# A change to a kernel

A Trainium2 kernel in Tile for eight cores. Each change is traced through the code before it is run; then its result is given, and at the end why.

## The inputs

From the reference program:

~~~python
D_MODEL = 1024
BATCH = 1
SEQ = 512
DEPTH = 2
CHUNK = 64
Q_BLOCK = 128
N_MIXERS = 2
N_RET_LAYERS = (DEPTH + 1) // 2
N_DIFF_LAYERS = DEPTH // 2
MIX_WIDTH = D_MODEL
MEM_LEN = 256
MEM_HEADS = 4
MEM_HEAD_DIM = 64
MEM_WIDTH = MEM_HEADS * MEM_HEAD_DIM
MAIN_WIDTH = MIX_WIDTH - MEM_WIDTH
RET_HEADS = 6
RET_V_DIM = MAIN_WIDTH // RET_HEADS
RET_QK_DIM = RET_V_DIM // 2
DIFF_HEADS = 6
DIFF_HEAD_DIM = MAIN_WIDTH // (2 * DIFF_HEADS)
DIFF_V_DIM = 2 * DIFF_HEAD_DIM
IN_WIDTH = 3 * MAIN_WIDTH + MEM_WIDTH
FFN_DIM = -(-8 * D_MODEL // (3 * 256)) * 256
EPS = 1e-6
kernel_name = 'hybrid_retention_diffattn_block'
_drawn_inputs = setup_float32
def setup_float32(seed: int = 0) -> dict:
    key = jax.random.key(0)
    ks = jax.random.split(key, 24)
    n = jax.random.normal
    f = jnp.float32
    def gain(k, shape):
        return 1.0 + 0.02 * n(k, shape, f)
    return {
        'x': n(ks[0], (BATCH, SEQ, D_MODEL), f),
        'mem': n(ks[1], (BATCH, MEM_LEN, D_MODEL), f),
        'attn_norm_w': gain(ks[2], (DEPTH, D_MODEL)),
        'w_in': n(ks[3], (DEPTH, D_MODEL, IN_WIDTH), f) * D_MODEL ** -0.5,
        'w_out': n(ks[4], (DEPTH, MIX_WIDTH, D_MODEL), f) * MIX_WIDTH ** -0.5,
        'mem_norm_w': gain(ks[5], (D_MODEL,)),
        'w_mem_kv': n(ks[6], (DEPTH, D_MODEL, 2 * MEM_WIDTH), f) * D_MODEL ** -0.5,
        'mem_q_norm_w': gain(ks[7], (DEPTH, MEM_HEAD_DIM)),
        'mem_k_norm_w': gain(ks[8], (DEPTH, MEM_HEAD_DIM)),
        'ret_gn_w': gain(ks[9], (N_RET_LAYERS, RET_HEADS, RET_V_DIM)),
        'diff_q_norm_w': gain(ks[10], (N_DIFF_LAYERS, DIFF_HEAD_DIM)),
        'diff_k_norm_w': gain(ks[11], (N_DIFF_LAYERS, DIFF_HEAD_DIM)),
        'diff_lambda_q1': 0.1 * n(ks[12], (N_DIFF_LAYERS, DIFF_HEAD_DIM), f),
        'diff_lambda_k1': 0.1 * n(ks[13], (N_DIFF_LAYERS, DIFF_HEAD_DIM), f),
        'diff_lambda_q2': 0.1 * n(ks[14], (N_DIFF_LAYERS, DIFF_HEAD_DIM), f),
        'diff_lambda_k2': 0.1 * n(ks[15], (N_DIFF_LAYERS, DIFF_HEAD_DIM), f),
        'diff_subln_w': gain(ks[16], (N_DIFF_LAYERS, DIFF_V_DIM)),
        'ffn_norm_w': gain(ks[17], (DEPTH, D_MODEL)),
        'w_gate_up': n(ks[18], (DEPTH, D_MODEL, 2 * FFN_DIM), f) * D_MODEL ** -0.5,
        'w_down': n(ks[19], (DEPTH, FFN_DIM, D_MODEL), f) * FFN_DIM ** -0.5,
    }
def setup_float32(seed=0):
    import zlib
    import numpy as np
    out = dict(_drawn_inputs(seed))
    spreads = {}
    factors = {'mem_norm_w': 8.0,
     'mem_q_norm_w': 8.0,
     'mem_k_norm_w': 8.0,
     'ret_gn_w': 4.634,
     'diff_q_norm_w': 5.833,
     'diff_k_norm_w': 6.27,
     'diff_lambda_q2': 200.0,
     'diff_subln_w': 109.597,
     'ffn_norm_w': 2.803,
     'diff_lambda_q1': 2.959}
    for name, (base, spread) in spreads.items():
        noise = np.random.default_rng([zlib.crc32(name.encode()), seed]).standard_normal(out[name].shape)
        drawn = base * np.exp(spread * noise) if base else spread * noise
        out[name] = __import__('jax').numpy.asarray(drawn.astype(out[name].dtype))
    for name, factor in factors.items():
        out[name] = (out[name] * factor).astype(out[name].dtype)
    return out
def setup_inputs():
    return {k: jnp.asarray(v).astype(jnp.bfloat16) for k, v in setup_float32(0).items()}
~~~

## The kernel

This version passes the check below. Parts that the changes do not touch are left out, as marked.

~~~python
import math
import numpy as np
import concourse.bass as bass
import concourse.tile as tile
from concourse import mybir
AF = mybir.ActivationFunctionType
OP = mybir.AluOpType
AX = mybir.AxisListType
BF = mybir.dt.bfloat16
FH = mybir.dt.float16
F32 = mybir.dt.float32
ALL = [list(range(8))]
EPS = 1e-6
LAMBDA_INIT = 0.8 - 0.6 * math.exp(-0.3 * 1)
# ... lines 15 to 21 stand in the diff
def _tables():
    a = np.arange(128)[:, None].astype(np.float64)
    b = np.arange(512)[None, :].astype(np.float64)
    dec = np.zeros((8, 128, 512), np.float32)
    bias = np.zeros((8, 128, 512), np.float32)
    for c in range(8):
        h = c % 6
        lg = math.log(1.0 - 2.0 ** (-5.0 - h))
        d = np.exp(lg * np.abs(b - a)) * 64 ** -0.5
        dec[c] = np.where(b // 64 >= a // 64, d, 0.0)
        slope = 2.0 ** (-8.0 * (h + 1) / 6)
        j = b - 384
        bias[c] = np.where(np.floor(j / 64) <= a // 64, -slope * np.abs(a - j), -1e30)
    return dec.astype(np.float16), bias
def kernel(tc, ins, outs):
    nc = tc.nc
    out = outs[0]
    pid = nc.partition_id()
    head = pid % 6
    dec_np, bias_np = _tables()
    dec_d = nc.inline_tensor(dec_np, name="dec_table")
    bias_d = nc.inline_tensor(bias_np, name="bias_table")
    V, S, G, T = nc.vector, nc.scalar, nc.gpsimd, nc.tensor
    NLE = "natural_log_exp_and_others"
    with (
        tc.sbuf_pool(name="wp", bufs=1) as wp,
        tc.sbuf_pool(name="cp", bufs=1) as cp,
        tc.sbuf_pool(name="sp", bufs=2) as sp,
        tc.tile_pool(name="dp", bufs=1, space=bass.MemoryType.DRAM) as dp,
        tc.psum_pool(name="pp", bufs=8) as pp,
    ):
        def ps(dt=F32):
            return pp.tile([128, 512], dt, name="ps", tag="ps")
        def after(inst, prev, sync=False):
# ... lines 56 to 63 stand in the diff
                after(pre, region["pre"])
            region["pre"], region["insts"] = pre, []
        def lut(*a, **k):
            i = S.activation(*a, **k)
# ... lines 68 to 88 stand in the diff
        w_qk0 = wp.tile([128, 8, 128], BF, name="w_qk0")
        w_g0 = wp.tile([128, 8, 128], BF, name="w_g0")
        w_v = [wp.tile([128, 8, 128], BF, name=f"w_v{l}") for l in range(2)]
        w_q1 = wp.tile([128, 8, 128], BF, name="w_q1")
        w_k1 = wp.tile([128, 8, 128], BF, name="w_k1")
        w_qc = [wp.tile([128, 8, 256], BF, name=f"w_qc{l}") for l in range(2)]
        w_mk = [wp.tile([128, 8, 256], BF, name=f"w_mk{l}") for l in range(2)]
        w_mv = [wp.tile([128, 8, 256], BF, name=f"w_mv{l}") for l in range(2)]
        w_o = [wp.tile([128, 8, 1024], BF, name=f"w_o{l}", tag=f"w_o{l}") for l in range(2)]
        w_gt = [wp.tile([128, 8, FF], BF, name=f"w_gt{l}") for l in range(2)]
        w_up = [wp.tile([128, 8, FF], BF, name=f"w_up{l}") for l in range(2)]
        w_dn = [wp.tile([128, 3, 1024], BF, name=f"w_dn{l}") for l in range(2)]
        dec = cp.tile([128, 512], FH, name="dec")
        bias = cp.tile([128, 512], F32, name="bias")
        gate_ev = []
        def dma(dst, src):
            d = nc.sync.dma_start(out=dst, in_=src)
            for g in gate_ev:
                after(d, g, sync=True)
        def load(dst, src, n=1):
# ... lines 109 to 132 stand in the diff
            dma(w_dn[l][0:96, 2, :], ins["w_down"][l, 256:352, :])
        def loads_3():
            load(w_up[0][:], wview("w_gate_up", 0, pid * FF + 2816, FF), 2)
            load_dn(0)
        def loads_4():
            load(w_mk[1][:], wview("w_mem_kv", 1, 0, 256))
            load(w_mv[1][:], wview("w_mem_kv", 1, 256, 256))
            for i, nm in enumerate(["diff_lambda_q1", "diff_lambda_q2", "diff_lambda_k1", "diff_lambda_k2"]):
                dma(lamr[:, i, :], ins[nm][:, :])
            load(w_k1[:], wview("w_in", 1, pid * 128 + 768, 128))
            load(w_q1[:], wview("w_in", 1, pid * 128, 128))
            load(w_v[1][:], wview("w_in", 1, pid * 128 + 1536, 128))
            load(w_qc[1][:], wview("w_in", 1, 2304, 256))
            dma(bias[:], bias_d[bass.ds(pid, 1), :, :].rearrange("a p f -> p (a f)"))
        def loads_5():
            load(w_o[1][:, 0:4], wview("w_out", 1, 0, 1024)[:, 0:4], 2)
        def loads_6():
            load(w_o[1][:, 4:8], wview("w_out", 1, 0, 1024)[:, 4:8], 2)
            load(w_gt[1][:], wview("w_gate_up", 1, pid * FF, FF), 2)
            load(w_up[1][:], wview("w_gate_up", 1, pid * FF + 2816, FF), 2)
            load_dn(1)
        ident_f = cp.tile([128, 128], F32, name="ident_f")
        V.tensor_copy(ident_f[:], ident[:])
        ones = cp.tile([128, 128], BF, name="ones")
        V.memset(ones[:], 1.0)
        bones = cp.tile([128, 128], BF, name="bones")
# ... lines 159 to 162 left out
        V.tensor_copy(bones_f[:], bones[:])
        ones_f = cp.tile([1, 128], F32, name="ones_f")
        V.memset(ones_f[:], 1.0)
        eps = cp.tile([128, 1], F32, name="eps")
        V.memset(eps[:], EPS)
        kz = cp.tile([128, 512], FH, name="kz")
        G.memset(kz[64:128, :], 0.0)
        qbd = cp.tile([128, 2, 128], F32, name="qbd")
        G.memset(qbd[:], 0.0)
        cols = cp.tile([128, 40], F32, name="cols")
        p_c = ps()
        T.matmul(p_c[:, 0:40], vecs[:], ident[0:40, 0:40], start=True, stop=True)
        V.tensor_copy(cols[:], p_c[:, 0:40])
        c2 = cp.tile([128, 8], F32, name="c2")
        def small_cols():
            V.tensor_copy(vec2[0:6, 64:128], vec2[0:6, 0:64])
            p_c2 = ps()
            T.matmul(p_c2[:, 0:8], vec2[0:8, :], ident[0:8, 0:8], start=True, stop=True)
            V.tensor_copy(c2[:], p_c2[:, 0:8])
# ... lines 182 to 188 stand in the diff
            lsum = cp.tile([1, 2], F32, name="lsum")
            V.tensor_reduce(lsum[:], lprod[:], AX.X, OP.add)
            lut(lsum[:], lsum[:], AF.Exp)
            lam1 = cp.tile([1, 1], F32, name="lam1")
            V.tensor_tensor(lam1[:], lsum[:, 1:2], lsum[:, 0:1], OP.subtract)
# ... lines 194 to 200 stand in the diff
        def norm_T(px, n, wcol, want_lo, nm, h=None, hl=None):
            p3 = px.rearrange("p (a b) -> p a b", a=8)
            sq = sp.tile([128, 8, n], BF, name="sq" + nm, tag="sq")
            S.activation(sq[:], p3, AF.Square)
            xw = sp.tile([128, 8, n], F32, name="xw" + nm, tag="xw", bufs=1)
            V.tensor_tensor(xw[:], p3, wcol.unsqueeze(2).broadcast_to([128, 8, n]), OP.mult)
            p = ps()
            for k in range(8):
                T.matmul(p[:, 0:n], ones[:], sq[:, k, :], start=k == 0, stop=k == 7)
            rs = sp.tile([128, n], F32, name="rso" + nm, tag="rso")
            rstd_of(rs[:], p[:, 0:n], 1024)
            h = h or sp.tile([128, 8, n], FH, name="h" + nm, tag="hown")
            rb = rs[:, :].unsqueeze(1).broadcast_to([128, 4, n])
            for g in (0, 4):
                V.tensor_tensor(h[:, g:g + 4, :], xw[:, g:g + 4, :], rb, OP.mult)
            if not want_lo:
                return h, None
            hl = hl or sp.tile([128, 8, n], FH, name="hl" + nm, tag="hlo", bufs=1)
# ... lines 219 to 222 left out
        def exchange(pairs, stream=None, **kw):
            with tc.collective(replica_groups=ALL, shared_outs=[d for d, _ in pairs], sems=len(pairs), stream=stream) as cc:
                incs = []
                for sem, (d, s) in zip(cc.sems, pairs):
                    incs.append(cc.remote_dma_broadcast_einops(d, s, remote_sem=sem, **kw))
                for sem, inc, (d, s) in zip(cc.sems, incs, pairs):
                    cc.wait_inc(sem, inc, acquire=[d])
                gate_ev[:] = [cc.triggers[0]]
        def gather_h(h):
            hh = [sp.tile([128, 8, 4, 64], FH, name=f"hT{g}", tag=f"hT{g}", bufs=1) for g in range(2)]
            exchange([(hh[g][:], h[:, 4 * g:4 * g + 4, :]) for g in range(2)], repeat="R p k f -> S p R k f")
            return lambda k: hh[k // 4][:, :, k % 4, :]
# ... lines 235 to 238 left out
        def mem_norm():
            p = ps()
            for k in range(8):
                T.matmul(p[:, k * 32:(k + 1) * 32], mem_own[:, k * 128:(k + 1) * 128], ident[0:32, 0:32], start=True, stop=True)
            norm_T(p[:, 0:256], 32, cols[:, 32:40], True, "m", memh, meml)
        def mem_k(l):
            pk = ps()
            for hp in range(2):
                for k in range(8):
                    for i, m in enumerate((memh, meml)):
                        T.matmul(pk[:, hp * 32:(hp + 1) * 32], w_mk[l][:, k, hp * 128:(hp + 1) * 128], m[:, k, :],
                                 start=k == 0 and i == 0, stop=k == 7 and i == 1)
            sq = sp.tile([128, 64], F32, name="sqm", tag="sqm", bufs=1)
            S.activation(sq[:], pk[:, 0:64], AF.Square)
            p2 = ps()
            T.matmul(p2[:, 0:64], bones_f[:], sq[:], start=True, stop=True)
            rs = sp.tile([128, 64], F32, name="rsm", tag="rsm", bufs=1)
            rstd_of(rs[:], p2[:, 0:64], 64)
            ks = sp.tile([128, 64], F32, name="ks", tag="ks", bufs=1)
            V.scalar_tensor_tensor(ks[:], pk[:, 0:64], c2[:, 4 + l:5 + l], rs[:], OP.mult, OP.mult)
            return ks
        def mem_v(l):
            pv = ps()
            for k in range(8):
                T.matmul(pv[0:32, 0:256], memh[:, k, :], w_mv[l][:, k, :], start=k == 0, stop=k == 7)
            vs = sp.tile([32, 256], FH, name="vs", tag="vs", bufs=1)
            V.tensor_copy(vs[:], pv[0:32, 0:256])
            return vs
        def mem_share(l, ks, vs):
            vd = dp.tile([256, 256], FH, name=f"vd{l}")
            with tc.collective(replica_groups=ALL, shared_outs=[mk[l][:], vd[:]], sems=2, stream="mem") as cc:
                i0 = cc.remote_dma_broadcast_einops(mk[l][:], ks[:].rearrange("p (a f) -> p a f", a=2), remote_sem=cc.sems[0], repeat="R p a f -> S p R a f")
                i1 = cc.remote_dma_broadcast_einops(vd[:], vs[:], remote_sem=cc.sems[1], repeat="R p f -> S (R p) f")
                cc.wait_inc(cc.sems[0], i0, acquire=[mk[l][:]])
                cc.wait_inc(cc.sems[1], i1, acquire=[vd[:]])
                gate_ev[:] = [cc.triggers[0]]
            nc.scalar.dma_start(out=mv[l][:], in_=vd[:].rearrange("(t p) f -> p t f", p=128))
        def mem_q(l, h, hl):
            pq = ps()
            for hp in range(2):
                for k in range(8):
                    for i, m in enumerate((h, hl)):
                        T.matmul(pq[:, hp * 64:(hp + 1) * 64], w_qc[l][:, k, hp * 128:(hp + 1) * 128], m[:, k, :],
                                 start=k == 0 and i == 0, stop=k == 7 and i == 1)
            sq = sp.tile([128, 128], F32, name="sqq", tag="sqq", bufs=1)
            S.activation(sq[:], pq[:, 0:128], AF.Square)
            p2 = ps()
            T.matmul(p2[:, 0:128], bones_f[:], sq[:], start=True, stop=True)
            rs = sp.tile([128, 128], F32, name="rsq", tag="rsq", bufs=1)
            rstd_of(rs[:], p2[:, 0:128], 64)
            for hh in range(2):
                a, b = hh * 64, hh * 64 + 64
                V.scalar_tensor_tensor(qbd[a:b, :, a:b], pq[a:b, 0:128].rearrange("p (a b) -> p a b", a=2),
                                       c2[a:b, 2 + l:3 + l], rs[a:b, :].rearrange("p (a b) -> p a b", a=2), OP.mult, OP.mult)
        def mem_scores(l):
            p_s = ps()
            for hp in range(2):
                T.matmul(p_s[:, hp * 256:(hp + 1) * 256], qbd[:, hp, :], mk[l][:, :, hp, :], start=True, stop=True)
            nm = sp.tile([128, 2], F32, name="nm", tag="nmm")
            V.tensor_reduce(nm[:], p_s[:].rearrange("p (a b) -> p a b", a=2), AX.X, OP.max, negate=True)
            P = sp.tile([128, 2, 256], FH, name="Pm", tag="Pm", bufs=1)
            sm = sp.tile([128, 2], F32, name="sm", tag="smm")
            for hp in range(2):
                lut(P[:, hp, :], p_s[:, hp * 256:(hp + 1) * 256], AF.Exp, bias=nm[:, hp:hp + 1], accum_out=sm[:, hp:hp + 1])
            return P, sm
        def mem_out(l, P, sm):
            V.reciprocal(sm[:], sm[:])
            dg = sp.tile([128, 2, 128], FH, name="dgm", tag="dgm")
# ... lines 307 to 309 left out
            for hp in range(2):
                for jt in range(2):
                    i = hp * 2 + jt
                    T.matmul(p_t[:, i * 128:(i + 1) * 128], P[:, hp, jt * 128:(jt + 1) * 128], dg[:, hp, :], start=True, stop=True)
            PT = sp.tile([128, 512], FH, name="PTm", tag="PTm", bufs=1)
            S.copy(PT[:], p_t[:])
            p_o = ps()
            for hp in range(2):
                for jt in range(2):
                    i = hp * 2 + jt
                    T.matmul(p_o[:, hp * 128:(hp + 1) * 128], mv[l][:, jt, hp * 128:(hp + 1) * 128], PT[:, i * 128:(i + 1) * 128],
                             start=jt == 0, stop=jt == 1)
            om = sp.tile([128, 2, 64], FH, name="om", tag="om")
            for hh in range(2):
                a, b = hh * 64, hh * 64 + 64
                V.tensor_copy(om[a:b, :, :], p_o[a:b, 0:256].rearrange("p (a b) -> p a b", a=2)[:, :, a:b])
            return om
        def project(ws, hr, order):
            pw = [ps() for _ in ws]
            for i, g in order:
# ... lines 330 to 407 stand in the diff
                for c in range(2):
# ... lines 409 to 463 stand in the diff
            pu = [None] * 3
            def mms(p, w, m, g):
                n = min(128, FF - m * 128)
                for k in range(4 * g, 4 * g + 4):
                    T.matmul(p[0:n, :], w[:, k, m * 128:m * 128 + n], hr(k), start=k == 0, stop=k == 7)
            def gate(m):
                n = min(128, FF - m * 128)
                sl = sp.tile([128, 512], FH, name="sl", tag="sg")
                lut(sl[0:n, :], pg[m][0:n, :], AF.Silu)
                return sl
            def mult(m, sl):
                n = min(128, FF - m * 128)
                V.tensor_tensor(act[0:n, m, :], pu[m][0:n, :], sl[0:n, :], OP.mult)
            pg[0], pu[0], pg[1], pu[1] = ps(), ps(), ps(), ps()
            mms(pg[0], w_gt[l], 0, 0)
            mms(pu[0], w_up[l], 0, 0)
            mms(pg[1], w_gt[l], 1, 0)
            mms(pg[0], w_gt[l], 0, 1)
            sl = gate(0)
            mms(pu[0], w_up[l], 0, 1)
            mult(0, sl)
            mms(pg[1], w_gt[l], 1, 1)
            sl = gate(1)
            mms(pu[1], w_up[l], 1, 0)
            mms(pu[1], w_up[l], 1, 1)
            mult(1, sl)
            pg[2], pu[2] = ps(), ps()
            for g in range(2):
                mms(pg[2], w_gt[l], 2, g)
            sl = gate(2)
# ... lines 494 to 506 stand in the diff
                            T.matmul(pd[i][:], w_dn[l][0:n, m, ct * 128:(ct + 1) * 128], act[0:n, m, :], start=m == 0, stop=m == 2)
                        if 2 in ms:
                            src = pd[i][:].rearrange("p (r c) -> p r c", r=8)
                            if i % 2 == 0:
                                V.tensor_copy(snd[g][:, :, i, :], src)
                            else:
                                S.copy(snd[g][:, :, i, :], src)
# ... lines 514 to 571 stand in the diff
~~~

## The check

Each version is built for the chip and then run in the instruction-level simulator with its race detector on. The run must end, and the outputs must be finite and agree with the reference within bounds. A version can fail by a data race, a semaphore race, a deadlock, NaN or inf, wrong values, a read of memory that it has not written, or a refusal by the build. The simulator fills memory that was never written with NaN and refuses most reads of bytes that still belong to an earlier tile. Tile gives a tile its slot at its first write; tiles of one tag take their slots in the order in which the code first writes them, while other ready work may be reordered; a deadlock over slots is found when the kernel is built. The race detector takes semaphore waits and drains, with what follows from them, as order. Queue order serves between TensorE's matmuls and transposes, except in the row-tile case below; on another engine it does not order a compute instruction's write after an earlier compute instruction's read, whatever the distance. It also counts as data races, when nothing orders them, two engines on one PSUM bank and 32-partition quadrant, reads included; two matmuls from different row tiles of one tiling mode into one bank and quadrant; and two Pool instructions in which different Q7 cores both read or both write the same 16 partitions, the cores being counted from each operand's start partition. A wait on an engine's compute instruction covers its earlier compute instructions. Most reads of SBUF or PSUM bytes last written under another tensor's name are refused, padding included.

## Change 1, to the kernel above

~~~diff
--- before.py
+++ after.py
@@ -15,7 +15,6 @@
 FF = 352
 def input_shard_spec():
     return {
-        "x": (None, ("core_a", "core_b", "hbm"), None),
         "mem": (None, ("core_a", "core_b", "hbm"), None),
         "w_down": (None, ("core_a", "core_b", "hbm"), None),
     }
@@ -56,8 +55,8 @@
             cls = mybir.DependencyClass.Sync if sync else mybir.DependencyClass.NoSync
             tc.add_manual_dep(inst.ins, prev.ins.name, mybir.DependencyInfo(cls, mybir.DependencyReason.DATA), reason="order")
         region = {"pre": None, "insts": []}
-        def table(silu):
-            pre = S.preload_act_table(AF.Silu) if silu else S.preload_act_table_set(NLE)
+        def table(name):
+            pre = S.preload_act_table(AF.Silu) if name == "silu" else S.preload_act_table_set(name)
             for i in region["insts"]:
                 after(pre, i)
             if region["pre"] is not None:
@@ -68,21 +67,26 @@
             after(i, region["pre"])
             region["insts"].append(i)
             return i
-        table(False)
+        table(NLE)
         ident = cp.tile([128, 128], FH, name="ident")
         G.memset(ident[:], 1.0)
         G.affine_select(out=ident[:], in_=ident[:], pattern=[[-1, 128]], compare_op=OP.is_equal,
                         fill=0.0, base=0, channel_multiplier=1)
-        x_own = cp.tile([64, 1024], BF, name="x_own")
+        ident_b = cp.tile([128, 128], BF, name="ident_b")
+        V.tensor_copy(ident_b[:], ident[:])
+        x_own = sp.tile([64, 1024], BF, name="x_own", tag="xw", bufs=1)
+        xf = [sp.tile([128, 2, 1024], BF, name=f"xf{i}", tag=f"rcv{i}", bufs=1) for i in range(2)]
+        xT = [sp.tile([128, 4, 512], FH, name=f"xTf{g}", tag=f"hT{g}", bufs=1) for g in range(2)]
         mem_own = cp.tile([32, 1024], BF, name="mem_own")
         vecs = cp.tile([40, 128], BF, name="vecs")
         vec2 = cp.tile([32, 128], BF, name="vec2")
         V.memset(vec2[:], 0.0)
         lamr = cp.tile([1, 4, 64], BF, name="lamr")
-        nc.sync.dma_start(out=x_own[:], in_=ins["x"][0])
         nc.scalar.dma_start(out=vecs[0:16, :], in_=ins["attn_norm_w"][:, :].flatten().rearrange("(a b) -> a b", b=128))
         nc.scalar.dma_start(out=vecs[16:32, :], in_=ins["ffn_norm_w"][:, :].flatten().rearrange("(a b) -> a b", b=128))
         nc.scalar.dma_start(out=vecs[32:40, :], in_=ins["mem_norm_w"][:].rearrange("(a b) -> a b", b=128))
+        for t in range(4):
+            nc.sync.dma_start(out=xf[t // 2][:, t % 2, :], in_=ins["x"][0, t * 128:(t + 1) * 128, :])
         nc.sync.dma_start(out=mem_own[:], in_=ins["mem"][0])
         def wview(name, l, c0, n):
             return ins[name][l, :, bass.ds(c0, n)].rearrange("(k p) c -> p k c", p=128)
@@ -109,24 +113,24 @@
             k = dst.shape[1] // n
             for i in range(n):
                 dma(dst[:, i * k:(i + 1) * k], src[:, i * k:(i + 1) * k])
-        load(w_mk[0][:], wview("w_mem_kv", 0, 0, 256))
-        load(w_g0[:], wview("w_in", 0, pid * 128 + 1536, 128))
         load(w_qk0[:, :, 0:64], wview("w_in", 0, pid * 64, 64))
         load(w_qk0[:, :, 64:128], wview("w_in", 0, pid * 64 + 384, 64))
-        def loads_1():
-            dma(vec2[2:4, 0:64], ins["mem_q_norm_w"][:, :])
-            dma(vec2[4:6, 0:64], ins["mem_k_norm_w"][:, :])
-            dma(vec2[0:1, 0:64], ins["diff_q_norm_w"][:, :])
-            dma(vec2[1:2, 0:64], ins["diff_k_norm_w"][:, :])
-            dma(vec2[6:7, :], ins["ret_gn_w"][0, bass.ds(head, 1), :])
-            dma(vec2[7:8, :], ins["diff_subln_w"][:, :])
-            load(w_v[0][:], wview("w_in", 0, pid * 128 + 768, 128))
-            load(w_qc[0][:], wview("w_in", 0, 2304, 256))
-            load(w_mv[0][:], wview("w_mem_kv", 0, 256, 256))
-            dma(dec[:], dec_d[bass.ds(pid, 1), :, :].rearrange("a p f -> p (a f)"))
-            load(w_o[0][:, 0:4], wview("w_out", 0, 0, 1024)[:, 0:4], 2)
+        dma(dec[:], dec_d[bass.ds(pid, 1), :, :].rearrange("a p f -> p (a f)"))
+        load(w_v[0][:], wview("w_in", 0, pid * 128 + 768, 128))
+        nc.scalar.dma_start(out=vec2[2:4, 0:64], in_=ins["mem_q_norm_w"][:, :])
+        nc.scalar.dma_start(out=vec2[4:6, 0:64], in_=ins["mem_k_norm_w"][:, :])
+        nc.scalar.dma_start(out=vec2[0:1, 0:64], in_=ins["diff_q_norm_w"][:, :])
+        nc.scalar.dma_start(out=vec2[1:2, 0:64], in_=ins["diff_k_norm_w"][:, :])
+        nc.scalar.dma_start(out=vec2[7:8, :], in_=ins["diff_subln_w"][:, :])
+        dma(vec2[6:7, :], ins["ret_gn_w"][0, bass.ds(head, 1), :])
+        dma(x_own[:], ins["x"][0, bass.ds(pid * 64, 64), :])
+        load(w_mk[0][:], wview("w_mem_kv", 0, 0, 256))
+        load(w_mv[0][:], wview("w_mem_kv", 0, 256, 256))
+        load(w_qc[0][:], wview("w_in", 0, 2304, 256))
+        load(w_g0[:], wview("w_in", 0, pid * 128 + 1536, 128))
         def loads_2():
-            load(w_o[0][:, 4:8], wview("w_out", 0, 0, 1024)[:, 4:8], 2)
+            load(w_o[0][:], wview("w_out", 0, 0, 1024), 4)
+        def loads_2b():
             load(w_gt[0][:], wview("w_gate_up", 0, pid * FF, FF), 2)
         def load_dn(l):
             dma(w_dn[l][:, 0:2, :], ins["w_down"][l, 0:256, :].rearrange("(k p) c -> p k c", p=128))
@@ -182,7 +186,9 @@
             V.tensor_scalar(c2[:, 7:8], c2[:, 7:8], 1.0 - LAMBDA_INIT, None, OP.mult)
             V.tensor_scalar(c2[:, 0:1], c2[:, 0:1], 0.125, None, OP.mult)
             V.tensor_scalar(c2[:, 2:4], c2[:, 2:4], 0.125, None, OP.mult)
-        neglam = cp.tile([128, 1], F32, name="neglam")
+            V.tensor_scalar(c2[:, 6:7], c2[:, 6:7], 0.5, None, OP.mult)
+        onelam = cp.tile([128, 2], F32, name="onelam")
+        V.memset(onelam[:, 0:1], 1.0)
         def make_lambda():
             lprod = cp.tile([1, 2, 64], F32, name="lprod")
             V.tensor_tensor(lprod[:], lamr[:, 0:2, :], lamr[:, 2:4, :], OP.mult)
@@ -194,7 +200,7 @@
             V.tensor_scalar(lam1[:], lam1[:], -LAMBDA_INIT, None, OP.add)
             p_l = ps()
             T.matmul(p_l[:, 0:1], ones_f[:], lam1[:], start=True, stop=True)
-            V.tensor_copy(neglam[:], p_l[:, 0:1])
+            V.tensor_copy(onelam[:, 1:2], p_l[:, 0:1])
         def rstd_of(dst, ss, n):
             lut(dst, ss, AF.Ln, bias=eps[0:dst.shape[0], :], scale=1.0 / n)
             lut(dst, dst, AF.Exp, scale=-0.5)
@@ -330,78 +336,142 @@
                 for k in range(4 * g, 4 * g + 4):
                     T.matmul(pw[i][:], ws[i][:, k, :], hr(k), start=k == 0, stop=k == 7)
             return pw
-        def flip_v(p):
-            vT = sp.tile([128, 512], FH, name="vT", tag="vT", bufs=1)
-            S.copy(vT[:], p[:])
-            p2 = ps(FH)
-            for t in range(4):
-                T.transpose(p2[:, t * 128:(t + 1) * 128], vT[:, t * 128:(t + 1) * 128], ident[:])
-            v = sp.tile([128, 512], FH, name="v", tag="v", bufs=1)
-            V.tensor_copy(v[:], p2[:])
-            return v
-        def head_norm(po, wcol, gate, dst, n=256):
+        def head_rs(po, n=256, tail=()):
             sq = sp.tile([128, n], BF, name="sqh", tag="sqh")
             S.activation(sq[:], po, AF.Square)
             p2 = ps()
-            T.matmul(p2[:, 0:n], ones[:], sq[:], start=True, stop=True)
+            T.matmul(p2[:, 0:n], ones[:], sq[:], start=True, stop=not tail, skip_group_check=bool(tail))
+            for i, e in enumerate(tail):
+                T.matmul(p2[:, i * 128:(i + 1) * 128], e.broadcast_to([128, 128]), ident_f[:], start=False,
+                         stop=i == len(tail) - 1, skip_group_check=True)
             rs = sp.tile([128, n], F32, name="rsh", tag="rsh")
-            rstd_of(rs[:], p2[:, 0:n], 128)
-            if gate is None:
-                V.scalar_tensor_tensor(dst, po, wcol, rs[:], OP.mult, OP.mult)
+            if tail:
+                lut(rs[:], p2[:, 0:n], AF.Ln, scale=1.0 / 128)
+                lut(rs[:], rs[:], AF.Exp, scale=-0.5)
             else:
-                o1 = sp.tile([128, n], FH, name="o1", tag="o1")
-                V.scalar_tensor_tensor(o1[:], po, wcol, rs[:], OP.mult, OP.mult)
-                V.tensor_tensor(dst, o1[:], gate, OP.mult)
-        def retention(hr, send, mem_h):
-            ks = mem_k(0)
-            pg, pqk, pv = project([w_g0, w_qk0, w_v[0]], hr, [(0, 0), (1, 0), (0, 1), (1, 1), (2, 0), (2, 1)])
-            sg = sp.tile([128, 512], FH, name="sg", tag="sg")
-            lut(sg[:], pg[:], AF.Silu)
-            table(False)
-            vs = mem_v(0)
-            mem_share(0, ks, vs)
-            loads_2()
+                rstd_of(rs[:], p2[:, 0:n], 128)
+            return rs
+        def head_norm(po, wcol, dst):
+            rs = head_rs(po)
+            V.scalar_tensor_tensor(dst, po, wcol, rs[:], OP.mult, OP.mult)
+        def embed():
+            ss = cp.tile([128, 4], F32, name="ss")
+            junk = sp.tile([128, 1024], BF, name="junk", tag="sq")
+            for t in range(4):
+                src = xf[t // 2][:, t % 2, :]
+                p = pp.tile([128, 8, 128], BF, name="psx", tag="ps")
+                for k in range(8):
+                    T.transpose(p[:, k, :], src[:, k * 128:(k + 1) * 128], ident_b[:])
+                ts = slice(t * 128, (t + 1) * 128)
+                V.tensor_tensor(xT[0][:, :, ts], p[:, 0:4, :], cols[:, 0:4].unsqueeze(2).broadcast_to([128, 4, 128]), OP.mult)
+                V.tensor_tensor(xT[1][:, 0:2, ts], p[:, 4:6, :], cols[:, 4:6].unsqueeze(2).broadcast_to([128, 2, 128]), OP.mult)
+                for k in (6, 7):
+                    S.activation(xT[1][:, k - 4, ts], p[:, k, :], AF.Copy, scale=cols[:, k:k + 1])
+                S.activation(junk[:], src, AF.Square, accum_out=ss[:, t:t + 1])
+            rs4 = cp.tile([128, 4], F32, name="rs4")
+            rs2 = cp.tile([128, 4], F32, name="rs2")
+            e4 = cp.tile([128, 4], F32, name="e4")
+            lut(rs4[:], ss[:], AF.Ln, bias=eps[:], scale=1.0 / 1024)
+            lut(rs2[:], rs4[:], AF.Exp, scale=-1.0)
+            lut(rs4[:], rs4[:], AF.Exp, scale=-0.5)
+            G.tensor_scalar(e4[:], ss[:], 128 * EPS / 1024, 128 * EPS * EPS, OP.mult, OP.add)
+            return rs4, rs2, e4
+        def retention(send):
+            hr = lambda k: xT[k // 4][:, k % 4, :]
+            rs4, rs2, e4 = embed()
+            (pqk,) = project([w_qk0], hr, [(0, 0), (0, 1)])
+            mem_norm()
             qk = sp.tile([128, 512], FH, name="qk", tag="qk", bufs=1)
             V.tensor_copy(qk[:], pqk[:])
             S.copy(kz[0:64, :], pqk[64:128, :])
-            v = flip_v(pv)
+            pv = ps()
+            for t in range(4):
+                for k in range(8):
+                    T.matmul(pv[:, t * 128:(t + 1) * 128], hr(k)[:, t * 128:(t + 1) * 128], w_v[0][:, k, :], start=k == 0, stop=k == 7)
+            v = sp.tile([128, 512], FH, name="v", tag="v", bufs=1)
+            S.copy(v[:], pv[:])
             pss = []
             for t in range(4):
                 n = 512 - 128 * t
                 p_s = ps()
                 T.matmul(p_s[:, 0:n], kz[:, t * 128:(t + 1) * 128], qk[:, t * 128:512], start=True, stop=True)
                 pss.append(p_s)
-            po = ps()
+            small_cols()
+            ks = mem_k(0)
+            sTs = []
             for t in range(4):
                 n = 512 - 128 * t
                 sT = sp.tile([128, 512], FH, name="sT", tag="sT")
-                V.tensor_tensor(sT[:, 0:n], pss[t][:, 0:n], dec[:, 0:n], OP.mult)
+                V.scalar_tensor_tensor(sT[:, 0:n], pss[t][:, 0:n], rs2[:, t:t + 1], dec[:, 0:n], OP.mult, OP.mult)
+                sTs.append(sT)
+                if t == 0:
+                    po = ps()
                 T.matmul(po[:, t * 128:512], v[:, t * 128:(t + 1) * 128], sT[:, 0:n], start=t == 0, stop=t == 3)
-            mem_q(0, *mem_h)
+            vs = mem_v(0)
+            mem_share(0, ks, vs)
+            loads_2()
+            rsh = [head_rs(po[:, g * 256:(g + 1) * 256], tail=[e4[:, 2 * g + i:2 * g + i + 1] for i in range(2)]) for g in range(2)]
+            p_x = ps()
+            for k in range(8):
+                T.matmul(p_x[:, k * 64:(k + 1) * 64], x_own[:, k * 128:(k + 1) * 128], ident[0:64, 0:64], start=True, stop=True)
+            x0 = sp.tile([128, 512], F32, name="x0", tag="xT")
+            S.copy(x0[:], p_x[:])
+            h, hl = norm_T(p_x[:], 64, cols[:, 0:8], True, "a")
+            mem_q(0, h, hl)
+            p_r = ps()
+            for t in range(4):
+                T.matmul(p_r[:, t * 128:(t + 1) * 128], rs4[:, t:t + 1].broadcast_to([128, 128]), ident_f[:], start=True, stop=True)
+            rsb = sp.tile([128, 512], F32, name="rsb", tag="rs5")
+            S.copy(rsb[:], p_r[:])
+            (pg,) = project([w_g0], hr, [(0, 0), (0, 1)])
+            z = sp.tile([128, 512], F32, name="z", tag="sc", bufs=3)
+            V.tensor_tensor(z[:], pg[:], rsb[:], OP.mult)
+            table("exp_and_others")
+            th = sp.tile([128, 512], F32, name="th", tag="sc", bufs=3)
+            lut(th[:], z[:], AF.Tanh, scale=0.5)
+            o1 = sp.tile([128, 512], FH, name="o1", tag="sg")
             for g in range(2):
                 c = slice(g * 256, g * 256 + 256)
-                head_norm(po[:, c], c2[:, 6:7], sg[:, c], send[:, c])
-            return mem_out(0, *mem_scores(0))
-        def block_norm(p, wcol, dsts):
-            sq = sp.tile([128, 512], BF, name="sqb", tag="sq")
-            S.activation(sq[:], p[:], AF.Square)
-            p2 = ps()
-            T.matmul(p2[:], bones[:], sq[:], start=True, stop=True)
-            rs = sp.tile([128, 512], F32, name="rsb", tag="rs5")
-            rstd_of(rs[:], p2[:], 64)
-            for a, b, d in dsts:
-                V.scalar_tensor_tensor(d[a:b, :], p[a:b, :], wcol[a:b, :], rs[a:b, :], OP.mult, OP.mult)
+                V.scalar_tensor_tensor(o1[:, c], po[:, c], c2[:, 6:7], rsh[g][:], OP.mult, OP.mult)
+            V.scalar_tensor_tensor(z[:], th[:], 1.0, z[:], OP.add, OP.mult)
+            V.tensor_tensor(send[:], o1[:], z[:], OP.mult)
+            mP = mem_scores(0)
+            table(NLE)
+            return x0, mem_out(0, *mP)
         def diffattn(hr, send, mem_h):
             mem_q(1, *mem_h)
-            pk, pq, pv = project([w_k1, w_q1, w_v[1]], hr, [(0, 0), (1, 0), (0, 1), (1, 1), (2, 0), (2, 1)])
+            pk, pq = ps(), ps()
+            def proj(p, w, g):
+                for k in range(4 * g, 4 * g + 4):
+                    T.matmul(p[:], w[:, k, :], hr(k), start=k == 0, stop=k == 7)
+            def bsum(p):
+                sq = sp.tile([128, 512], BF, name="sqb", tag="sq")
+                S.activation(sq[:], p[:], AF.Square)
+                return sq
+            def brs(sq):
+                p2 = ps()
+                T.matmul(p2[:], bones[:], sq[:], start=True, stop=True)
+                rs = sp.tile([128, 512], F32, name="rsb", tag="rs5")
+                rstd_of(rs[:], p2[:], 64)
+                return rs
+            proj(pk, w_k1, 0)
+            proj(pq, w_q1, 0)
+            proj(pk, w_k1, 1)
+            sqk = bsum(pk)
+            proj(pq, w_q1, 1)
+            sqq = bsum(pq)
+            rk = brs(sqk)
+            pv = ps()
+            proj(pv, w_v[1], 0)
+            rq = brs(sqq)
+            proj(pv, w_v[1], 1)
             kT = sp.tile([128, 512], FH, name="kT", tag="qk", bufs=1)
-            block_norm(pk, c2[:, 1:2], [(0, 128, kT)])
+            V.scalar_tensor_tensor(kT[:], pk[:], c2[:, 1:2], rk[:], OP.mult, OP.mult)
+            vT = sp.tile([128, 512], FH, name="vT", tag="vT", bufs=1)
+            S.copy(vT[:], pv[:])
             qn = sp.tile([128, 512], FH, name="qn", tag="qn", bufs=1)
-            block_norm(pq, c2[:, 0:1], [(0, 128, qn)])
-            v = flip_v(pv)
-            mP = mem_scores(1)
-            make_lambda()
-            order = (3, 2, 1, 0)
+            for c in (slice(256, 512), slice(0, 256)):
+                V.scalar_tensor_tensor(qn[:, c], pq[:, c], c2[:, 0:1], rq[:, c], OP.mult, OP.mult)
             scs = {}
             def scores(t):
                 n = 128 * (t + 1)
@@ -409,55 +479,68 @@
                     p = ps()
                     T.matmul(p[:, 0:n], qn[64 * c:64 * c + 64, t * 128:(t + 1) * 128], kT[64 * c:64 * c + 64, 0:n], start=True, stop=True)
                     scs[t, c] = p
+            nm = sp.tile([128, 8], F32, name="nmd", tag="nm", bufs=1)
+            sm = sp.tile([128, 8], F32, name="smd", tag="sm", bufs=1)
+            Ps = {}
             def soft(t):
                 n = 128 * (t + 1)
-                nm = sp.tile([128, 2], F32, name="nmd", tag="nm")
-                sm = sp.tile([128, 2], F32, name="smd", tag="sm")
-                P = sp.tile([128, 2, 512], FH, name="Pd", tag="Pd")
+                P = sp.tile([128, 2, 512], FH, name="Pd", tag="Pd", bufs=3)
                 for c in range(2):
+                    i = 2 * t + c
                     sc = sp.tile([128, 512], F32, name="sc", tag="sc", bufs=3)
-                    V.tensor_tensor_reduce(sc[:, 0:n], scs[t, c][:, 0:n], bias[:, 512 - n:512], -1.0, 3.0e38, OP.add, OP.min, nm[:, c:c + 1])
-                    lut(P[:, c, 0:n], sc[:, 0:n], AF.Exp, bias=nm[:, c:c + 1], scale=-1.0, accum_out=sm[:, c:c + 1])
-                return P, sm
-            def diag(sm):
-                V.reciprocal(sm[:], sm[:])
-                V.tensor_tensor(sm[:, 1:2], sm[:, 1:2], neglam[:], OP.mult)
-                dg = sp.tile([128, 2, 128], FH, name="dgd", tag="dgm")
+                    V.tensor_tensor_reduce(sc[:, 0:n], scs[t, c][:, 0:n], bias[:, 512 - n:512], -1.0, 3.0e38, OP.add, OP.min, nm[:, i:i + 1])
+                    lut(P[:, c, 0:n], sc[:, 0:n], AF.Exp, bias=nm[:, i:i + 1], scale=-1.0, accum_out=sm[:, i:i + 1])
+                Ps[t] = P
+            def flip(t):
+                n = 128 * (t + 1)
+                P = Ps[t]
+                dg = sp.tile([128, 2, 128], FH, name="dgd", tag="dgd")
+                r = sp.tile([128, 2], F32, name="rr", tag="rr")
+                V.tensor_tensor(r[:], onelam[:], sm[:, 2 * t:2 * t + 2], OP.divide)
                 for c in range(2):
-                    G.tensor_scalar(dg[:, c, :], ident[:], sm[:, c:c + 1], None, OP.mult)
-                return dg
-            def flip(t, P, dg):
-                n = 128 * (t + 1)
+                    V.tensor_scalar(dg[:, c, :], ident[:], r[:, c:c + 1], None, OP.mult)
                 p_a = ps()
                 for jt in range(t + 1):
                     for c in range(2):
                         T.matmul(p_a[:, jt * 128:(jt + 1) * 128], P[:, c, jt * 128:(jt + 1) * 128], dg[:, c, :], start=c == 0, stop=c == 1)
                 aT = sp.tile([128, 512], FH, name="aT", tag="sT")
-                V.tensor_copy(aT[:, 0:n], p_a[:, 0:n])
-                return aT
+                return p_a, aT
             def pv_mm(t, po, aT):
                 o = (t % 2) * 128
                 for jt in range(t + 1):
                     T.matmul(po[:, o:o + 128], v[:, jt * 128:(jt + 1) * 128], aT[:, jt * 128:(jt + 1) * 128],
                              start=jt == 0, stop=jt == t)
             scores(3)
+            p2 = ps(FH)
+            for t in range(4):
+                T.transpose(p2[:, t * 128:(t + 1) * 128], vT[:, t * 128:(t + 1) * 128], ident[:])
+            v = sp.tile([128, 512], FH, name="v", tag="v", bufs=1)
             scores(2)
-            prev = None
+            soft(3)
+            S.copy(v[:], p2[:])
+            scores(1)
+            soft(2)
+            pa3, aT3 = flip(3)
+            V.tensor_copy(aT3[:], pa3[:])
+            soft(1)
+            scores(0)
+            mP = mem_scores(1)
+            pa2, aT2 = flip(2)
             po = ps()
-            for i, t in enumerate(order):
-                P, sm = soft(t)
-                if i + 2 < 4:
-                    scores(order[i + 2])
-                dg = diag(sm)
-                aT = flip(t, P, dg)
-                pv_mm(t, po, aT)
-                if t in (2, 0):
-                    c = slice((t // 2) * 256, (t // 2) * 256 + 256)
-                    head_norm(po[:, 0:256], c2[:, 7:8], None, send[:, c])
-                    po = ps()
-                if t == 2:
-                    om = mem_out(1, *mP)
-            return om
+            pv_mm(3, po, aT3)
+            S.copy(aT2[:, 0:384], pa2[:, 0:384])
+            soft(0)
+            pv_mm(2, po, aT2)
+            pa1, aT1 = flip(1)
+            S.copy(aT1[:, 0:256], pa1[:, 0:256])
+            pa0, aT0 = flip(0)
+            po2 = ps()
+            pv_mm(1, po2, aT1)
+            V.tensor_copy(aT0[:, 0:128], pa0[:, 0:128])
+            pv_mm(0, po2, aT0)
+            head_norm(po[:, 0:256], c2[:, 7:8], send[:, 256:512])
+            head_norm(po2[:, 0:256], c2[:, 7:8], send[:, 0:256])
+            return mem_out(1, *mP)
         def ffn(l, hr, p_x, after_up=None):
             act = sp.tile([128, 3, 512], FH, name="act", tag="act", bufs=1)
             pg = [None] * 3
@@ -494,13 +577,13 @@
             for g in range(2):
                 mms(pu[2], w_up[l], 2, g)
             mult(2, sl)
-            table(False)
+            table(NLE)
             rcv = [sp.tile([128, 8, 256], FH, name=f"rcv{g}", tag=f"rcv{g}", bufs=1) for g in range(2)]
             snd = [sp.tile([128, 8, 4, 64], FH, name=f"snd{g}", tag=f"snd{g}", bufs=1) for g in range(2)]
             for g in range(2):
                 pd = [ps() for _ in range(4)]
-                for ms in ((0, 1), (2,)):
-                    for i in range(4):
+                for ms, cts in (((0, 1), range(4)), ((2,), range(4))) if g == 0 else [((0, 1, 2), (i,)) for i in range(4)]:
+                    for i in cts:
                         ct = g * 4 + i
                         for m in ms:
                             n = min(128, FF - m * 128)
@@ -514,58 +597,59 @@
             exchange([(rcv[g][:], snd[g][:].rearrange("p r c f -> p r (c f)")) for g in range(2)], rearrange="R p S f -> S p R f")
             if l == 0:
                 loads_5()
+            if l == 1:
+                return rcv
             for g in range(2):
                 for r in range(8):
                     T.matmul(p_x[:, g * 256:(g + 1) * 256], ident[:], rcv[g][:, r, :], start=False, stop=r == 7 and g == 1, skip_group_check=True)
+            mem_share(1, mem_k(1), mem_v(1))
+            make_lambda()
+        p_x = None
+        for l in range(2):
+            send = sp.tile([128, 512], FH, name="send", tag="send", bufs=1)
             if l == 0:
-                mem_share(1, mem_k(1), mem_v(1))
-        p_x = ps()
-        for k in range(8):
-            T.matmul(p_x[:, k * 64:(k + 1) * 64], x_own[:, k * 128:(k + 1) * 128], ident[0:64, 0:64], start=True, stop=True)
-        for l in range(2):
-            h, hl = norm_T(p_x[:], 64, cols[:, 8 * l:8 * l + 8], True, "a")
-            hr = gather_h(h)
-            xT = sp.tile([128, 512], F32, name="xT", tag="xT")
-            after(S.copy(xT[:], p_x[:]), region["insts"][-1])
-            if l == 0:
-                loads_1()
-                mem_norm()
-                small_cols()
-                table(True)
+                xT_own, om = retention(send)
             else:
+                h, hl = norm_T(p_x[:], 64, cols[:, 8:16], True, "a")
+                hr = gather_h(h)
+                xT_own = sp.tile([128, 512], F32, name="xT", tag="xT")
+                after(S.copy(xT_own[:], p_x[:]), region["insts"][-1])
                 loads_6()
-            p_y = ps()
-            T.matmul(p_y[:], ident_f[:], xT[:], start=True, stop=False, skip_group_check=True)
-            send = sp.tile([128, 512], FH, name="send", tag="send", bufs=1)
-            om = (retention if l == 0 else diffattn)(hr, send, (h, hl))
+                om = diffattn(hr, send, (h, hl))
             orx = sp.tile([128, 8, 64], FH, name="orx", tag="orx", bufs=1)
             exchange([(orx[:], send[:].rearrange("p (r f) -> p r f", r=8))], rearrange="R p S f -> S p R f")
             if l == 0:
+                loads_2b()
                 loads_3()
-            for kk in (6, 7, 0, 1, 2, 3, 4, 5):
+            p_y = ps()
+            T.matmul(p_y[:], ident_f[:], xT_own[:], start=True, stop=False, skip_group_check=True)
+            order = (0, 1, 2, 3, 4, 5, 6, 7) if l == 0 else (6, 7, 0, 1, 2, 3, 4, 5)
+            for kk in order:
                 for ct in range(8):
                     T.matmul(p_y[:, ct * 64:(ct + 1) * 64], w_o[l][:, kk, ct * 128:(ct + 1) * 128],
-                             om[:, kk - 6, :] if kk >= 6 else orx[:, kk, :], start=False, stop=kk == 5, skip_group_check=True)
+                             om[:, kk - 6, :] if kk >= 6 else orx[:, kk, :], start=False, stop=kk == order[-1], skip_group_check=True)
             h2, _ = norm_T(p_y[:], 64, cols[:, 16 + 8 * l:24 + 8 * l], False, "f")
-            table(True)
+            table("silu")
             x2 = sp.tile([128, 512], F32, name="x2", tag="xT")
             after(S.copy(x2[:], p_y[:]), region["pre"])
             hr2 = gather_h(h2)
             if l == 0:
                 loads_4()
-            p_x = ps()
-            T.matmul(p_x[:], ident_f[:], x2[:], start=True, stop=False, skip_group_check=True)
-            ffn(l, hr2, p_x)
-        xf = sp.tile([128, 8, 64], F32, name="xf", tag="xT")
+                p_x = ps()
+                T.matmul(p_x[:], ident_f[:], x2[:], start=True, stop=False, skip_group_check=True)
+            rcv = ffn(l, hr2, p_x)
         ob = sp.tile([64, 8, 128], BF, name="ob", tag="hlo", bufs=1)
         oall = wp.tile([64, 2, 8, 512], BF, name="oall", tag="w_o0")
         for g in range(2):
-            V.tensor_copy(xf[:, g * 4:(g + 1) * 4, :].rearrange("p a b -> p (a b)"), p_x[:, g * 256:(g + 1) * 256])
             p = ps()
             for i in range(4):
-                T.transpose(p[0:64, i * 128:(i + 1) * 128], xf[:, g * 4 + i, :], ident_f[:])
+                ct = g * 4 + i
+                T.matmul(p[0:64, i * 128:(i + 1) * 128], x2[:, ct * 64:(ct + 1) * 64], ident_f[:], start=True, stop=False, skip_group_check=True)
+            for r in range(8):
+                for i in range(4):
+                    T.matmul(p[0:64, i * 128:(i + 1) * 128], rcv[g][:, r, i * 64:(i + 1) * 64], ident[:], start=False,
+                             stop=r == 7, skip_group_check=True)
             V.tensor_copy(ob[:, g * 4:(g + 1) * 4, :].rearrange("p a b -> p (a b)"), p[0:64, :])
-        exchange([(oall[:, g], ob[:, g * 4:(g + 1) * 4, :].rearrange("p a b -> p (a b)")) for g in range(2)], repeat="R p f -> S p R f")
-        for g in range(2):
+            exchange([(oall[:, g], ob[:, g * 4:(g + 1) * 4, :].rearrange("p a b -> p (a b)"))], stream=f"out{g}", repeat="R p f -> S p R f")
             (nc.sync if g == 0 else nc.scalar).dma_start(
                 out=out[0][:, g * 512:(g + 1) * 512].rearrange("(r p) d -> p r d", p=64), in_=oall[:, g])
~~~

### Trace

1. The diff, hunk by hunk.
 - Shard spec: `"x"` leaves, so each core sees all 512 rows.
 - `table` takes a set name.
 - `x_own` moves from `cp` to `sp` with `tag="xw", bufs=1`. `xf` takes tags `rcv0`/`rcv1`, `xT` takes `hT0`/`hT1`. `ident_b` is new. Four DMAs fill `xf`.
 - Loads: `loads_1` is dissolved into the prologue. `dma(x_own[:], ...)` is in the prologue.
 - `small_cols`: `c2[:, 6:7]` is halved. `neglam` becomes `onelam`.
 - `head_rs`, `embed`, and new `retention` and `diffattn`: PSUM tag `ps` (8 slots), tags `sc`, `sg`, `sT`, `sq`, `dgd`, `rr`, `Pd`.
 - `ffn`: loop order for g=1, early return for l=1, `mem_share(1)` moved in.
 - Main loop: layer 0 has no gather before mixing. The tail sums `rcv` straight into a transposed output and uses two output exchanges.

2. Shard spec and `x`. `ins["x"][0, t * 128:(t + 1) * 128, :]` for t = 0..3 covers rows 0..511. `x_own` takes `bass.ds(pid * 64, 64)`, at most rows 448..511 for pid 7. Both are in bounds for SEQ = 512.

3. Tables. The calls are `table(NLE)`, `table("exp_and_others")`, `table("silu")`. The Trainium skill's ScalarE page lists exp and tanh in `exp_and_others`. The functions run through `lut` between the exp call and the next `table(NLE)` are Tanh and the Exp in `mem_scores(0)`. `lut` orders each after the preload. This closes.

4. Shared tags `rcv` and `hT`. `xf[i]` is 2 x 1024 x 2 = 4096 bytes per partition, and `rcv` is 8 x 256 x 2 = 4096 bytes. `xT[g]` is 4 x 512 x 2 = 4096 bytes, and `hh[g]` is 8 x 4 x 64 x 2 = 4096 bytes. The last readers of `xf` are in `embed`, and the first `rcv` comes in `ffn(0)`. The last readers of `xT` are the `w_g0` projection, before `gather_h(h2)`. Neither release depends on a tile that waits for it.

5. Tag `xw`, one slot. Its users in code order are:
 - `x_own`, first written by `dma(x_own[:], ins["x"][0, bass.ds(pid * 64, 64), :])` in the prologue;
 - `xwm`, written by `V.tensor_tensor(xw[:], p3, ...)` in `norm_T`, called from `mem_norm()`;
 - `xwa`, from `norm_T(p_x[:], 64, cols[:, 0:8], True, "a")`; then the later norms.
 Question: is `x_own` released before `xwm` needs the slot? Its only reads are `T.matmul(p_x[:, k * 64:(k + 1) * 64], x_own[:, ...], ident[0:64, 0:64], ...)`, k = 0..7, in `retention`. In `retention` the order is `embed()`, `project([w_qk0], ...)`, `mem_norm()`, `pv`, `pss`, `small_cols()`, `ks = mem_k(0)`, `po`, `vs = mem_v(0)`, `mem_share`, `rsh`, and only then `p_x`. So `xwm` waits for eight matmuls that stand later in the code.

6. Question: can those matmuls be pulled ahead of `xwm`, being other ready work? Their operands `x_own` and `ident` are ready, but they first write `p_x = ps()`, of tag `ps`. Tiles of that tag are first written in code order. The `ps` tiles ahead of `p_x`, in code order:
 - four `psx`, then `pqk`;
 - `mem_norm`'s `p` and `norm_T`'s sum `p`;
 - `pv`, four `pss`, and `p_c2`;
 - `pk` in `mem_k(0)`;
 - `p2` in `mem_k`, `po`, `mem_v`'s `pv`, and two `p2` of `head_rs`.
 `pk` is first written by `T.matmul(pk[...], w_mk[l][:, k, ...], m[:, k, :], ...)` with m in `(memh, meml)`. `memh` is written by `V.tensor_tensor(h[:, g:g + 4, :], xw[:, g:g + 4, :], rb, OP.mult)`, from `xwm`.

7. The chain closes on itself. `xwm` needs the one `xw` slot, which needs `x_own` released, which needs the `p_x` matmuls. `p_x` must be first written after `pk`, `pk` needs `memh`, and `memh` needs `xwm`. No schedule breaks it, since both `xw` users name the same pool `sp`, the same tag and `bufs=1`. Could `xwm` take the slot before `x_own`? The `x_own` DMA is written first in the code, so it is first in the tag. In the version before the change `x_own` was `cp.tile([64, 1024], BF, name="x_own")` with its own space, so the cycle did not exist.

8. Cross-check that `xwm` does need `x_own` gone: `[64, 1024]` BF is 2048 bytes per partition, `[128, 8, 32]` F32 is 1024. A slot holds one tile, whatever the sizes, and a read of `x_own` after an overwrite would be refused; Tile waits instead. The lines 219 to 222 and 235 to 238 left out come after the `xw` write in `norm_T` and before `mem_norm`; they do not move the `p_x` matmuls.

9. `embed`. `psx` is `[128, 8, 128]` BF, 2048 bytes, one bank. Transposes write bf16 of the input dtype, unit step, even runs, as the PSUM page asks. V and S both read it; Tile serializes same-bank pairs. `e4` on `G` reads only SBUF. `junk` takes tag `sq` at 2048 bytes and nothing reads it. This closes.

10. `head_rs` with a tail. The first matmul starts over `p2[:, 0:256]`; two with `start=False` add `e4` into columns 0..127 and 128..255. The bits are set there, so they accumulate. The added value 128·EPS·(ss/1024 + EPS), after scale 1/128, is EPS·(ss/1024 + EPS): EPS over the squared token rstd. That matches scores scaled by `rs2` with the remaining query and value factors cancelled in the norm. Half of `c2[:, 6:7]` times (tanh(z/2)+1)·z gives silu. This closes.

11. `diffattn`. `P` has three slots: soft(3), soft(2), soft(1), then soft(0) after `flip(3)` has read P3. `sT` has two: `aT3`, `aT2`, then `aT1` after `pv_mm(3)`. `onelam[:, 1:2]` is written by `make_lambda()` in `ffn(0)`, before its read. No cycle appears here.

12. Tail. `p[0:64, i * 128:...]` starts with four fp32 matmuls, each with `start=True`, into one bank, and accumulates afterwards. Each start clears the bank's bits, so after i = 3 the bits of columns 0..383 are clear, and by the PSUM page the r = 0 matmuls would overwrite the `x2` part for i = 0..2. That would lose the residual in three of four blocks: wrong values, on every schedule, yet met only at run time.

13. Ranking. The slot cycle over `xw` and `ps` is certain, and is found when the kernel is built, ahead of any run. The cleared bits in the tail would be met only by a version that builds. The forecast is a deadlock over slots at build, with `x_own` holding the `xw` slot that `mem_norm` needs.

Verdict before the run: it deadlocks (chance of passing: 4 in 100).

### Result

The version deadlocked.

~~~text
concourse.bass_interp.DeadlockException: Deadlock detected!
Tile xwm_293 (needed by I-294, InstTensorTensor from kernel.py::212) is waiting for a slot of tag 'xw' of pool 'sp' (bufs=1); all of that tag's slots are held by x_own_121.
Tile sT_416 (needed by I-417, InstTensorScalarPtr from kernel.py::405) is waiting for a slot of tag 'sT' (without tag= or offset=, a tile's tag is its name) of pool 'sp' (bufs=2); all of that tag's slots are held by sT_409, sT_413.
If the tiles on a line above must be live at the same time, raise bufs= for their tag or give some of them another tag.
Core 0, ins I-307, InstTensorTensor from kernel.py::221 deadlocked waiting for instruction I-294, InstTensorTensor from kernel.py::212 to complete in instruction I-307
Core 0, ins I-308, InstTensorTensor from kernel.py::221 deadlocked waiting for instruction I-294, InstTensorTensor from kernel.py::212 to complete in instruction I-308
Core 0, ins I-309, InstTensorTensor from kernel.py::226 deadlocked waiting for instruction I-307, InstTensorTensor from kernel.py::221 to complete in instruction I-309
Core 0, ins I-309, InstTensorTensor from kernel.py::226 deadlocked waiting for instruction I-294, InstTensorTensor from kernel.py::212 to complete in instruction I-309
Core 0, ins I-310, InstTensorTensor from kernel.py::227 deadlocked waiting for instruction I-309, InstTensorTensor from kernel.py::226 to complete in instruction I-310
Core 0, ins I-310, InstTensorTensor from kernel.py::227 deadlocked waiting for instruction I-307, InstTensorTensor from kernel.py::221 to complete in instruction I-310
Core 0, ins I-310, InstTensorTensor from kernel.py::227 deadlocked waiting for instruction I-294, InstTensorTensor from kernel.py::212 to complete in instruction I-310
Core 0, ins I-311, InstTensorTensor from kernel.py::226 deadlocked waiting for instruction I-308, InstTensorTensor from kernel.py::221 to complete in instruction I-311
[cut]
~~~

## Trying a fix

Steps 5 to 7 found this fault: xwm_293 (I-294, line 212) waits for the one xw slot held by x_own_121. The sT_416 line follows from it, sT_409 and sT_413 waiting behind po. The message is cut. One repair gives x_own another home; step 12's cleared bits are mended too.

~~~diff
--- before.py
+++ after.py
@@ -75,5 +75,5 @@
         ident_b = cp.tile([128, 128], BF, name="ident_b")
         V.tensor_copy(ident_b[:], ident[:])
-        x_own = sp.tile([64, 1024], BF, name="x_own", tag="xw", bufs=1)
+        x_own = sp.tile([64, 1024], BF, name="x_own", tag="snd0", bufs=1)
         xf = [sp.tile([128, 2, 1024], BF, name=f"xf{i}", tag=f"rcv{i}", bufs=1) for i in range(2)]
         xT = [sp.tile([128, 4, 512], FH, name=f"xTf{g}", tag=f"hT{g}", bufs=1) for g in range(2)]
@@ -646,6 +646,5 @@
                 ct = g * 4 + i
                 T.matmul(p[0:64, i * 128:(i + 1) * 128], x2[:, ct * 64:(ct + 1) * 64], ident_f[:], start=True, stop=False, skip_group_check=True)
-            for r in range(8):
-                for i in range(4):
+                for r in range(8):
                     T.matmul(p[0:64, i * 128:(i + 1) * 128], rcv[g][:, r, i * 64:(i + 1) * 64], ident[:], start=False,
                              stop=r == 7, skip_group_check=True)
~~~

Tag snd0 is next written in ffn(0), after the last read of x_own, and its 4096 bytes already hold the 2048 of x_own, so no space is added. In the tail each column block finishes its nine matmuls before the next start clears the bank's bits. The remaining risk is a race or a numerical fault in the rewritten mixers that the build failure hid; the counts of PSUM and sT slots appear to close. Chance of passing: 77 in 100.

The patched version stopped with an error in the simulator.

~~~text
concourse.bass_interp.WorkerFailure: Worker process crashed during simulation: 1 (exit code 1), 2 (exit code 1), 3 (exit code 1), 4 (exit code 1), 5 (exit code 1), 6 (exit code 1), 7 (exit code 1), 8 (exit code 1)
Worker 1 raised NotImplementedError: DVE TensorTensor wait:S[Activation_88]>=73 out=[dt.float32@rr_1091_set:[[2, 128], [1, 2]]] in=[dt.float32@onelam_199_set:[[2, 128], [1, 2]], dt.float32@smd_1056_set+6:[[8, 128], [1, 2]]] op=AluOpType.divide  update:S[DVE_88]++1 layer=timed_kernel: divide has no VectorE implementation on trn2 (neuron-cc rejects it); use GpSimd
(The other workers' errors are in this exception's `raised`, and on stderr.)
~~~

### A second try, on top of the first

The first fault is gone: the version builds and simulates as far as `flip` in `diffattn`, where another fault that it hid now shows. The message names a DVE TensorTensor writing `rr_1091` from `onelam_199` and `smd_1056` with `op=AluOpType.divide`, and says that divide has no VectorE implementation on trn2. The line is `V.tensor_tensor(r[:], onelam[:], sm[:, 2 * t:2 * t + 2], OP.divide)`, which change 1 put in place of the former `V.reciprocal` and multiply by `neglam`. A repair has to supply 1/sum for c = 0 and the negated lambda over the sum for c = 1. A reciprocal into `r`, then a product with `onelam`, gives both and keeps the work on VectorE and `sm` unwritten. No other printed line uses `OP.divide`.

~~~diff
--- before.py
+++ after.py
@@ -497,5 +497,6 @@
                 dg = sp.tile([128, 2, 128], FH, name="dgd", tag="dgd")
                 r = sp.tile([128, 2], F32, name="rr", tag="rr")
-                V.tensor_tensor(r[:], onelam[:], sm[:, 2 * t:2 * t + 2], OP.divide)
+                V.reciprocal(r[:], sm[:, 2 * t:2 * t + 2])
+                V.tensor_tensor(r[:], r[:], onelam[:], OP.mult)
                 for c in range(2):
                     V.tensor_scalar(dg[:, c, :], ident[:], r[:, c:c + 1], None, OP.mult)
~~~

Both instructions are forms that the kernel used before the change, on [128, 2] float32 operands in SBUF, and Tile orders the in-place product after the reciprocal. One more rounding of float32 is far below the rounding of the float16 `dg`. No slot or byte is added. What remains is whatever stands after `flip(3)` and has not been simulated, among it the rest of the softmax, the two output exchanges and the final comparison. Chance of passing: 82 in 100.

The patched version passed the check.

The run confirms that the kernel with both tries applied passes; it was not run on a chip. It cures the slot cycle and the divide. The hunks of the first try never ran apart, so the tail hunk is not proven alone. That hunk gives up having all four `x2` matmuls ahead of the `rcv` sums; `start=i == 0` on them would keep that. The second forecast says that both instructions are used forms "on [128, 2] float32 operands": the old product, with `neglam`, was on one column.

## Why change 1 failed

The rule is the check's: tiles of one tag are first written in code order, and a slot passes on only when its tile is released. With one `xw` slot, that puts every read of `x_own` before `mem_norm()`, while order in tag `ps` puts those reads behind it. Before the change `x_own` was a `cp` tile with its own space, so nothing waited for it. Tag `snd0` has its next user in `ffn`, after those reads.

The second fault was a refused instruction: VectorE has no `divide` on trn2, as the simulator's message says. Before the change `diag` took `V.reciprocal` and then multiplied by `neglam`, so no divide was issued.

On a chip. The build stops while the instructions are being ordered, so no program exists and nothing reaches a chip.

The trace in hindsight. The forecast of a deadlock was right, and steps 5 to 7 decided it. False or missed:
- Step 1: "`loads_1` is dissolved into the prologue". Its `w_o[0][:, 0:4]` load went into `loads_2`. Also "`mem_share(1)` moved in": it already stood in `ffn`, under `if l == 0:`; what moved in is `make_lambda()`.
- Step 6: the list of `ps` tiles ahead of `p_x` starts at `psx`; `p_c` comes first, so 20 tiles precede `p_x`. The cycle stands.
- Step 10: "remaining query and value factors cancelled". `rs2` is the squared token rstd, covering key and value; only the query factor cancels.
- Step 11 looked for cycles in `diffattn` and passed over `OP.divide` on VectorE, which stopped the first patched version.

Step 8 spoke for left-out lines. Retention's `sT` tiles went unchecked. Step 12's cleared bits agree with the rule that the Trainium skill's PSUM page gives, but no run showed them: the first run stopped at the build, and both patched versions had the tail reordered.

To carry over. When a tile is moved onto a shared tag, check that its last read can run before the first write that needs its slot, with `bufs=1` the next one of that tag. A read that stands later in the code may still be pulled ahead; check whether first-write order in another tag, here PSUM `ps`, or its own operands keep it from doing so. When an operation is new to the kernel, check that its engine has it: a fault met at the build hides the ones that the simulator would meet.
